# A change to a kernel

A Trainium2 kernel in raw Bass. Each change is traced through the code before it is run; then its result is given, and at the end why.

## The inputs

From the reference program:

~~~python
D_MODEL = 1024
BATCH = 1
SEQ = 512
DEPTH = 1
HEAD_DIM = 64
PLE_DIM = 256
RMS_EPS = 1e-6
DIL_HEADS = 8
DIL_PATTERNS = ((128, 1), (512, 4), (2048, 16))
DIL_BLOCK = 128
NSA_HEADS = 8
NSA_KV_HEADS = 2
CMP_BLOCK = 32
CMP_STRIDE = 16
CMP_HIDDEN = 256
SLC_BLOCK = 64
SLC_TOP_N = 16
SLC_FORCE = 1e9
WIN_SIZE = 512
WIN_BLOCK = 128
NSA_Q_CHUNK = 64
N_EXPERTS = 64
TOP_K = 8
N_GROUPS = 8
TOP_GROUPS = 4
EXPERT_HIDDEN = 256
SHARED_HIDDEN = 256
ROUTED_SCALE = 2.5
MOE_BLOCK = 256
A_WIDTH = DIL_HEADS * HEAD_DIM
B_WIDTH = NSA_HEADS * HEAD_DIM
KV_WIDTH = NSA_KV_HEADS * HEAD_DIM
IN_SIZES = (A_WIDTH, A_WIDTH, A_WIDTH, B_WIDTH, KV_WIDTH, KV_WIDTH, KV_WIDTH, KV_WIDTH, KV_WIDTH, KV_WIDTH, 3 * NSA_HEADS, D_MODEL, D_MODEL)
IN_COLS = sum(IN_SIZES)
kernel_name = "hybrid_dilated_nsa_moe_block"
~~~

The reference program's inputs, by name, type and shape:

~~~text
x: float32 [1, 512, 1024]
p: float32 [1, 1, 512, 256]
g_mix: float32 [1, 1024]
w_in: float32 [1, 1024, 4888]
cmp_pos_k: float32 [1, 32, 64]
cmp_w1_k: float32 [1, 2048, 256]
cmp_b1_k: float32 [1, 256]
cmp_w2_k: float32 [1, 256, 64]
cmp_pos_v: float32 [1, 32, 64]
cmp_w1_v: float32 [1, 2048, 256]
cmp_b1_v: float32 [1, 256]
cmp_w2_v: float32 [1, 256, 64]
w_branch_a: float32 [1, 512, 1024]
w_branch_b: float32 [1, 512, 1024]
w_out: float32 [1, 1024, 1024]
g_ffn: float32 [1, 1024]
w_router: float32 [1, 1024, 64]
router_bias: float32 [1, 64]
w_gate: float32 [1, 64, 1024, 256]
w_up: float32 [1, 64, 1024, 256]
w_down: float32 [1, 64, 256, 1024]
ws_gate: float32 [1, 1024, 256]
ws_up: float32 [1, 1024, 256]
ws_down: float32 [1, 256, 1024]
g_ple: float32 [1, 1024]
w_ple_gate: float32 [1, 1024, 1024]
w_ple: float32 [1, 256, 1024]
g_final: float32 [1024]
~~~

## The kernel

This version passes the check below. Parts that the changes do not touch are left out, as marked.

~~~python
from contextlib import ExitStack
import numpy as np
import concourse.bass as bass
from concourse import mybir
F32 = mybir.dt.float32
F32R = mybir.dt.float32r
I32 = mybir.dt.int32
BF16 = mybir.dt.bfloat16
ALU = mybir.AluOpType
ACT = mybir.ActivationFunctionType
AX_X = mybir.AxisListType.X
P = 128
S = 512
D = 1024
NT = S // P
# ... lines 16 to 56 left out
def layouts(inputs):
# ... lines 58 to 60 left out
    for name, c in PIECES:
        cols = list(range(c, c + DH)) + list(range(c + 4 * DH, c + 5 * DH)) if name in TWO_PARTS else slice(c, c + P)
# ... lines 63 to 121 left out
def build(nc, a, dbg=None):
# ... lines 123 to 128 left out
    with ctx:
# ... lines 130 to 176 left out
        PIECE = {n: i for i, (n, _) in enumerate(pieces)}
# ... lines 178 to 182 left out
        for n, b_ in enumerate(buf_of):
# ... lines 184 to 186 left out
        for n, (name, _) in enumerate(pieces):
# ... lines 188 to 196 left out
        for n, (name, _) in enumerate(pieces):
# ... lines 198 to 258 left out
        last_unit = {p_: max(i for i, u in enumerate(units) if u["pair"] == p_) for p_ in range(8)}
        first_unit = {p_: min(i for i, u in enumerate(units) if u["pair"] == p_) for p_ in range(8)}
# ... lines 261 to 274 left out
        for f, v in enumerate(products):
# ... lines 276 to 280 left out
        for f, v in enumerate(products):
# ... lines 282 to 369 left out
        def front_tensor(pe):
            def part(f, j):
# ... lines 372 to 375 left out
                if v[0] == "wide":
# ... lines 377 to 379 left out
                    for k in range(2 * j, 2 * j + 2):
                        for i, (zx, zw) in enumerate(PASSES):
                            last = nc.tensor.matmul(out[:, :], w6_hl[:, slot_at[n], zw, k, :], x_hl[:, zx, k, :],
                                                    start=k + i == 0, stop=k == KD - 1 and i == 2)
                elif v[0] == "rows":
# ... lines 385 to 388 left out
                    for k in range(4 * (j % 2), 4 * (j % 2) + 4):
                        for i, (zx, zw) in enumerate(PASSES):
                            last = nc.tensor.matmul(out[:, (t % 2) * 256:(t % 2) * 256 + 256], x_hl[:, zx, k, t * P:(t + 1) * P],
                                                    w6_hl[:, slot_at[n]:slot_at[n] + 2, zw, k, :], start=k + i == 0, stop=k == KD - 1 and i == 2)
                else:
                    if j == 0:
                        pe.wait_ge(s_hg, 2)
                    for k in range(2 * j, 2 * j + 2):
                        for i, (zx, zw) in enumerate(PASSES):
# ... lines 398 to 737 left out
            if len(dims) == 3:
                return v.rearrange("p (a b c) -> p a b c", a=dims[0], b=dims[1])
            return v
        full = lambda r: [(r, 0, 128, 0)]
        trio = lambda a_, b_, c_: [[(v, row, 32, row) for row in (0, 32, 64)] + [(c_, 96, 32, 32 * i)] for i, v in enumerate((a_, b_))]
        pair_of = lambda a_, b_: [(a_, 0, 64, 0), (b_, 64, 64, 0)]
        UNITS = "TPPPPTTTTTTTTTTPTTPTTFTT"
        members = [r for r in range(NFULL + 2 * NTRIO) if r != BIGGEST]
        steps, n_full, n_trio, next_small = [], 0, 0, NFULL + 2 * NTRIO
        for u in UNITS:
            if u == "F":
                steps.append(full(BIGGEST + n_full))
                n_full += 1
            elif u == "P":
                steps.append(pair_of(next_small, next_small + 1))
                next_small += 2
            else:
                steps += trio(members[2 * n_trio], members[2 * n_trio + 1], next_small)
                n_trio += 1
                next_small += 1
        assert (n_full, n_trio, next_small) == (NFULL, NTRIO, NE)
        NS = len(steps)
        LEAD = 8
        GROUPS = [list(range(g, min(g + 4, NS))) for g in range(0, NS, 4)]
        first_step, last_step = {}, {}
        for s, u in enumerate(steps):
            for r, _, _, _ in u:
                first_step.setdefault(r, s)
                last_step[r] = s
        load_order = list(range(NPRE)) + sorted((r for r in first_step if r >= NPRE), key=lambda r: (first_step[r], steps[first_step[r]].index([v for v in steps[first_step[r]] if v[0] == r][0])))
        BUFFER = [1, 2, 3, 5, 0, 4]
        IN_HALVES = (4, 5)
        HALF_STEPS = 4
        slot_of, landed_at, landed_gu, before, holder = {}, {}, {}, {}, {}
        for x, r in enumerate(load_order):
            v = x if x < NSLOT else min(holder, key=lambda i: (last_step[holder[i]], i))
            if v in holder:
                before[r] = holder[v]
            landed_at[r] = 16 + (landed_at[before[r]] if r in before else 0)
            landed_gu[r] = (32 if x in IN_HALVES or r in before and last_step[before[r]] < HALF_STEPS else 16) + (landed_gu[before[r]] if r in before else 0)
            slot_of[r], holder[v] = BUFFER[v], r
        loads = sorted([(last_step[before[r]], 0, x, "gate_up") for x, r in enumerate(load_order) if r in before]
                       + [(last_step[before[r]] + 1, 1, x, "down") for x, r in enumerate(load_order) if r in before])
        posm = wk(NE * NT, NE, NT)
        LIST = 6
        tokw = wk(NE * NT * LIST // 2).bitcast(BF16).rearrange("p (c t e) -> p c t e", c=LIST, t=NT)
        wts = wk(NS)
        idx = wk(NS).bitcast(I32)
        dst = wk(NS).bitcast(I32)
        etab = wk(NOV).bitcast(I32)
        ntot = wk(1).bitcast(I32)
        q128 = wk(NOV)
        order = wk(NE).bitcast(I32)
        onehot = wk(NT * CAP // 2).bitcast(BF16).rearrange("p (a b) -> p a b", a=NT)
        listed, place4 = wk(4 * LIST, 4, LIST), wk(4)
        sg, hid = wk(EH), wk(EH)
        hT = wk(2 * CAP, 2, CAP)
        at_moe = at[0]
        assert at_moe <= WORK - 3072, at_moe
        onehot_too = work[:, at_moe + NT * NE:at_moe + NT * NE + NT * CAP // 2].bitcast(BF16).rearrange("p (a b) -> p a b", a=NT)
        sco, sel, selm, rep, wn, pos1 = (wk(NT * NE, NT, NE) for _ in range(6))
        wk16 = lambda n: wk(n // 2).bitcast(BF16)
        mask, smask = (wk16(NT * NE).rearrange("p (a b) -> p a b", a=NT) for _ in range(2))
        ones16, tri16, ident16 = (wk16(P) for _ in range(3))
        above, perm16, e_col16 = wk16(NE), wk16(NE), wk16(2)
        g8 = wk(NT * NG * 8, NT * NG, 8)
        gs, gm, gneg, rank = (wk(NT * NG, NT, NG) for _ in range(4))
        m8 = wk(NT * 8, NT, 8)
        wsum = wk(NT)
        cnt_sb = wk(P)
        keys, perm = (wk(NE) for _ in range(2))
        own_key, my_rank = wk(1), wk(1)
        wnT = wk(NT * P, NT, P)
        maskT = wk16(NT * P).rearrange("p (a b) -> p a b", a=NT)
        assert at[0] <= WORK, at[0]
        tile = C["slot"][:, 0:NOV]
        big = gateT[:, KD + 4:KD + 8, :].rearrange("p a b -> p (a b)")
        pair = big[:, 0:NT * NG * NG].rearrange("p (t a b) -> p t a b", t=NT, a=NG)
        pair2 = big[:, 256:256 + NT * NG * NG].rearrange("p (t a b) -> p t a b", t=NT, a=NG)
        shid = sb("shared_hidden", G0 + 6144, [P, NT, EH])
# ... lines 818 to 825 stand in the diff
        beyond, novT = small[:, 128:384], small[:, 384:512]
        ovs, nov, oven, rank2, rank3 = (small[:, o:o + n] for o, n in ((512, NE), (576, NE), (128, NE), (192, NOV), (224, NOV)))
        gu_at = [X0, X0 + 6144, X0 + 12288, R0, G0, Y0]
        down_at = [X0 + 4096, X0 + 10240, X0 + 16384, R0 + 4096, G0 + 4096, K0 + WORK - 3072]
        raw = [sb(f"gate_up{b}", o, [P, 2, 2048])[:, :, :] for b, o in enumerate(gu_at)]
        Wd = [sb(f"down{b}", o, [P, 2, D])[:, :, :] for b, o in enumerate(down_at)]
        osb_t = sb("rows_out", G0 + 6144, [P, 2, D])
        osb = [osb_t[:, b, :] for b in range(2)]
        xgT = sb("xgT", K0 + WORK - 1024, [P, KD, CAP])[:, :, :]
        xg_t = sb("xg", X0 + 18432, [P, 2, D])
        xg = [xg_t[:, b, :] for b in range(2)]
        cn = ("gu_half sig merged_pe merged mt_hi mt_lo wo_done h_done ms rr xn stored xt_done xt_dve xt_act r_done listing_pe listing_act listing_dve listing_pool "
              "gu_done silu hid hT_pe hT dn_done dn_out tables").split()
        M = {n: sem("m_" + n) for n in cn}
        LISTING = {}
        for engine, done in (("pe", "counts maskT_pe wnT_pe sorted sorted_too pos_pe before_pe offs_pe"), ("act", "sco maskT wnT part0 part1 part2"),
                             ("pool", "rest0 rest1"), ("dve", "mask wn cnt_sb perm perm32 smask order over_pe over")):
            for n, name in enumerate(done.split()):
                LISTING[name] = (M["listing_" + engine], n + 1)
        s_ws, s_wr, s_g2, s_wsd = sem("s_ws"), sem("s_wr"), sem("s_g2"), sem("s_wsd")
        s_raw = [sem(f"s_raw{b}") for b in range(NSLOT)]
        s_wd = [sem(f"s_wd{b}") for b in range(NSLOT)]
        xg_f = [sem(f"s_xg{b}") for b in range(2)]
        stored = [sem(f"s_stored{b}") for b in range(2)]
        dn = "oh list idx xt_pe x_in gu silu hid hT_pe hT dn o_dve o_act".split()
        E = {n: sem("e_" + n) for n in dn}
        s_xz = sem("s_xz")
        BL, BX, BH, BT2, BO = 0, (1, 2), 3, 4, (5, 6)
        def hot_of(s):
            return onehot_too if s in (1, 3) else onehot
        def weight_part(c):
            return tokw[:, 3 + c, :, :]
        def list_products(s, out):
            for r, row, n, _ in steps[s]:
                rows = slice(row, row + n)
                for t in range(NT):
                    last = nc.tensor.matmul(out[rows, :], hot_of(s)[:, t, rows], tokw[:, :, t, r], start=t == 0, stop=t == NT - 1)
            last.then_inc(E["list"], 1)
        def one_hot(dve, s):
            if s >= 2:
                dve.wait_ge(E["list"], s if s > 4 else s - 1)
            pieces = []
            for r, row, n, at_ in steps[s]:
                if pieces and pieces[-1][0] == r:
                    pieces[-1][2] += n
                else:
                    pieces.append([r, row, n, at_])
            for r, row, n, at_ in pieces:
                last = nc.vector.tensor_tensor(hot_of(s)[:, :, row:row + n], C["slot"][:, at_:at_ + n].unsqueeze(1).to_broadcast([P, NT, n]),
                                               posm[:, r, :].unsqueeze(2).to_broadcast([P, NT, n]), ALU.is_equal)
            last.then_inc(E["oh"], 1)
        def take_lists(dve, g, src):
            n, to = len(GROUPS[g]), slice(GROUPS[g][0], GROUPS[g][-1] + 1)
            dve.wait_ge(E["list"], to.stop)
            nc.vector.tensor_copy(listed[:, 0:n, :], src[:, 0:LIST * n].rearrange("p (s c) -> p s c", s=n))
            dve.drain()
            nc.vector.scalar_tensor_tensor(out=place4[:, 0:n], in0=listed[:, 0:n, 0], scalar=float(S), in1=listed[:, 0:n, 1], op0=ALU.add, op1=ALU.add)
            nc.vector.tensor_tensor(listed[:, 0:n, 3], listed[:, 0:n, 3], listed[:, 0:n, 4], ALU.add)
            dve.drain()
            nc.vector.tensor_copy(idx[:, to], place4[:, 0:n])
            nc.vector.scalar_tensor_tensor(out=dst[:, to], in0=place4[:, 0:n], scalar=8.0, in1=listed[:, 0:n, 2], op0=ALU.mult, op1=ALU.add)
            nc.vector.tensor_tensor(wts[:, to], listed[:, 0:n, 3], listed[:, 0:n, 5], ALU.add).then_inc(E["idx"], 1)
        def gather(pool, s):
            if s >= 2:
                pool.wait_ge(E["xt_pe"], 2 * (s - 2) + 2)
            pool.wait_ge(E["idx"], s // 4 + 1)
            nc.gpsimd.indirect_dma_start(out=xg[s % 2], out_offset=None, in_=xn2_d,
                                         in_offset=bass.IndirectOffsetOnAxis(ap=idx[:, s:s + 1], axis=0),
                                         bounds_check=S - 1, oob_is_err=False).then_inc(xg_f[s % 2], 16)
        def load_gate_up(sp, e, r):
            sp.dma_start(raw[slot_of[r]].rearrange("p i n -> p (i n)"), a["w_gate_up"][e]).then_inc(s_raw[slot_of[r]], 16)
        def load_down(sp, e, r):
            sp.dma_start(Wd[slot_of[r]], a["w_down"][0].rearrange("e (p c) n -> e p c n", c=2)[e]).then_inc(s_wd[slot_of[r]], 16)
        def middle_sync(sp):
            for j in range(2, KD):
                load_piece(sp, WO_PIECE + j)
            sp.wait_ge(M["merged"], KD)
            sp.dma_start(wr, chunks(a["w_router"][0])).then_inc(s_wr, 16)
            sp.dma_start(rb, a["router_bias"][0].partition_broadcast(P)).then_inc(s_wr, 16)
            sp.dma_start(gbc2, a["g_ffn"][0].partition_broadcast(P)).then_inc(s_g2, 16)
# ... lines 906 to 946 left out
        def shared_down(pe, t, i, b):
            n = shared_order.index((t, i, b))
# ... lines 949 to 957 left out
        def shared_out(dve, t, i, b):
            dve.wait_ge(M["dn_done"], shared_order.index((t, i, b)) + 1)
# ... lines 960 to 963 left out
        def middle_tensor(pe):
# ... lines 965 to 972 left out
            for m in range(1, KD):
# ... lines 974 to 976 left out
                for i in range(2):
                    for k in range(4 * i, 4 * i + 4):
                        for j, (zx, zw) in enumerate(PASSES):
# ... lines 980 to 982 left out
            def out_proj(t, q, chunks_=range(KD)):
                lo = (2, 4, 0, 2)[q]
                for k in chunks_:
                    for i, (zx, zw) in enumerate(PASSES):
# ... lines 987 to 1295 left out
        def tables_before(dve, g):
            js = slice(16 * g, min(16 * g + 16, NOV))
            n = js.stop - js.start
            cmp_ = jcmp[:, 0:n, :]
            nc.vector.tensor_tensor(cmp_, oven.unsqueeze(1).to_broadcast([P, n, NE]),
                                    tile[:, js].unsqueeze(2).to_broadcast([P, n, NE]), ALU.is_le)
            dve.drain()
            nc.vector.tensor_reduce(rank2[:, js], cmp_, axis=AX_X, op=ALU.add)
            dve.drain()
            nc.vector.tensor_tensor(cmp_, cmp_, nov.unsqueeze(1).to_broadcast([P, n, NE]), ALU.mult)
            dve.drain()
            nc.vector.tensor_reduce(rank3[:, js], cmp_, axis=AX_X, op=ALU.add)
            dve.drain()
# ... lines 1309 to 1324 left out
        x3 = [sb(f"x3_{b}", o, [P, 2, KD, P], F32R) for b, o in enumerate((down6[5], gu6[0]))]
# ... lines 1326 to 1335 left out
        wg_lo = [sb(f"w_gate_lo{k}", o, [P, D], F32R)[:, :] for k, o in enumerate(wg_at)]
        hi_at = [gu6[3] + D * k for k in range(4)] + [down6[3] + D * k for k in range(2)] + [gu6[1] + D * (2 + k) for k in range(2)]
        wg_hi = [sb(f"w_gate_hi{k}", o, [P, D], F32R)[:, :] for k, o in enumerate(hi_at)]
        ring = [sb(f"rows{b}", o, [P, 4, D]) for b, o in enumerate((gu6[4], X0 + 16384, K0 + WORK - 4096, G0 + 4096))]
# ... lines 1340 to 1388 left out
        def experts_sync(sp):
# ... lines 1390 to 1407 left out
            sp.wait_ge(E["list"], 4)
# ... lines 1409 to 1439 left out
            x_of = {x: last_step[r] for x, r in enumerate(load_order)}
# ... lines 1441 to 1458 left out
                if s + 2 < NS:
                    gather(pool, s + 2)
                if s:
                    scatter(s - 1)
            scatter(NS - 1)
        def experts_tensor(pe):
            def move_rows(s):
                pe.wait_ge(xg_f[s % 2], 16 * (s // 2) + 16)
                for half in range(2):
                    gathered_transposes(half, xg[s % 2], E)
            def list_rows(n):
                pe.wait_ge(E["oh"], n + 1)
                o = LIST * (n % 8)
                list_products(n, bank[BL][:, o:o + LIST])
            def down(s):
                pe.wait_ge(E["hT"], s + 1)
                for r, _, _, _ in steps[s]:
                    if first_step[r] == s:
                        pe.wait_ge(s_wd[slot_of[r]], landed_at[r])
                if s:
                    pe.wait_ge(E["o_dve"], s)
                    pe.wait_ge(E["o_act"], s)
                step_down_products(s)
            pe.wait_ge(M["hid"], 3)
            move_rows(0)
            for t in range(2, NT):
                shared_transposes(pe, t)
            pe.wait_ge(M["hT"], 2)
            for s in range(NS):
                pe.wait_ge(E["x_in"], 2 * s + 2)
                for r, _, _, _ in steps[s]:
                    if first_step[r] == s:
                        pe.wait_ge(s_raw[slot_of[r]], landed_gu[r])
                behind_first, behind_turned, behind_rows, behind_shared = lists_in(s)
                gate_up_products(s)
                for n in behind_first + behind_turned:
                    list_rows(n)
                if s + 1 < NS:
                    move_rows(s + 1)
                for n in behind_rows:
                    list_rows(n)
                for v in shared_in.get(s, []):
                    shared_down(pe, *v)
                for n in behind_shared:
                    list_rows(n)
                if s == NS - 1:
                    pe.wait_ge(s_prow, 16)
                    for c in range(2):
                        for t in range(NT):
                            last = nc.tensor.transpose(bank[BX[c]][:, t * P:(t + 1) * P], prow[:, t, c * P:(c + 1) * P], ident)
                    last.then_inc(T["turned"], 1)
                if s:
                    down(s - 1)
                pe.wait_ge(E["hid"], s + 1)
                hidden_transposes(E)
            down(NS - 1)
        def experts_vector(dve):
            def rows_in(s):
                dve.wait_ge(E["xt_pe"], 2 * s + 2)
                nc.vector.tensor_copy(xgT[:, 4:8, :], psv(BX[1], 4, P)).then_inc(E["x_in"], 1)
            def rows_out(s):
                dve.wait_ge(E["dn"], s + 1)
                if s >= 2:
                    dve.wait_ge(stored[s % 2], 16 * (s // 2))
                nc.vector.tensor_scalar(osb[s % 2][:, 0:512], bank[BO[0]][:, :], wts[:, s:s + 1], None, ALU.mult).then_inc(E["o_dve"], 1)
            rows_in(0)
            for s in range(NS):
                if s == 1:
                    take_lists(dve, 1, bank[BL][:, 4 * LIST:8 * LIST])
                for n in [n for part in lists_in(s) for n in part]:
                    one_hot(dve, n)
                n = s + LEAD
                dve.wait_ge(E["silu"], s + 1)
                nc.vector.tensor_tensor(hid, sg, bank[BH][:, EH:2 * EH], ALU.mult).then_inc(E["hid"], 1)
                if s + 1 < NS:
                    rows_in(s + 1)
                if s >= 2 and n < NS and n == GROUPS[n // 4][-1]:
                    o = 4 * LIST * (n // 4 % 2)
                    take_lists(dve, n // 4, bank[BL][:, o:o + 4 * LIST])
                if s:
# ... lines 1539 to 1547 stand in the diff
            rows_out(NS - 1)
        def experts_scalar(act):
            def rows_in(s):
                act.wait_ge(E["xt_pe"], 2 * s + 1)
                nc.scalar.copy(xgT[:, 0:4, :], psv(BX[0], 4, P)).then_inc(E["x_in"], 1)
            def rows_out(s):
                act.wait_ge(E["dn"], s + 1)
                if s >= 2:
                    act.wait_ge(stored[s % 2], 16 * (s // 2))
                nc.scalar.activation(osb[s % 2][:, 512:1024], bank[BO[1]][:, :], ACT.Copy, scale=wts[:, s:s + 1]).then_inc(E["o_act"], 1)
            def round_gate(k):
                act.wait_ge(s_wg[2 if k >= 6 else k // 4], 16)
                nc.scalar.activation(wg_hi[k], wg_raw[k], ACT.Copy, scale=gpk[:, k:k + 1]).then_inc(T["w_hi"], 1)
            rows_in(0)
            for t in range(2, NT):
                shared_turned(act, t)
            for s in range(NS):
                act.wait_ge(E["gu"], s + 1)
                nc.scalar.activation(sg, bank[BH][:, 0:EH], ACT.Silu).then_inc(E["silu"], 1)
                if s + 1 < NS:
                    rows_in(s + 1)
                if s:
                    rows_out(s - 1)
                act.wait_ge(E["hT_pe"], s + 1)
                nc.scalar.copy(hT, psv(BT2, 2, P)).then_inc(E["hT"], 1)
            act.wait_ge(s_gpk, 16)
            act.wait_ge(E["gu"], x_last + 1)
            for k in (6, 7):
                round_gate(k)
            act.wait_ge(T["turned"], 1)
            for c in range(2):
                nc.scalar.copy(pTt[:, c, :], bank[BX[c]][:, :]).then_inc(T["turned_sb"], 1)
            rows_out(NS - 1)
            act.wait_ge(E["dn"], NS - 1)
            for k in range(6):
                round_gate(k)
        V = {n: sem("v_" + n) for n in "dve pe xg gate_up silu down stored".split()}
        OH, IDX, XT_IN, HID, HT_IN, O_ACT = range(1, 7)
        LISTED, XT_OUT, GU, HT_OUT, DN = 1, 3, 4, 5, 6
        for n in ("xt_pe", "hT_pe", "dn"):
            V[n] = V["pe"]
        s_tick2, s_tick3, s_tick5 = sem("s_tick2"), sem("s_tick3"), sem("s_tick5")
        slotq, w_v, idx_v, dst_v = sg[:, 0:CAP], sg[:, CAP:CAP + 1], sg[:, CAP + 1:CAP + 2].bitcast(I32), sg[:, CAP + 2:CAP + 3].bitcast(I32)
        listed1, place1 = listed[:, 0, :], place4[:, 0:2]
        wgu = gate_up[last6[4]]
        def overflow_sync(sp):
            sp.wait_ge(M["tables"], 2)
            more = sp.value_load(ntot[0:1, 0:1], min_val=0, max_val=NOV)
            with sp.If(more > 0):
                sp.wait_ge(E["gu"], NS)
                sp.wait_ge(E["dn"], NS)
                with sp.Fori(0, more) as j:
                    r = sp.value_load(etab[0:1, bass.ds(j, 1)], min_val=0, max_val=NE - 1)
                    e = sp.value_load(order[0:1, bass.ds(r, 1)], min_val=0, max_val=NE - 1)
                    sp.dma_start(raw[last6[4]].rearrange("p i n -> p (i n)"), a["w_gate_up"][e]).then_inc(V["gate_up"], 16)
                    sp.dma_start(Wd[last6[4]], a["w_down"][0].rearrange("e (p c) n -> e p c n", c=2)[e]).then_inc(V["down"], 16)
                    sp.wait_ge(V["stored"], 16 * j + 16)
                    sp.sem_inc(s_tick3, 1)
        def overflow_gpsimd(pool):
            pool.wait_ge(M["tables"], 2)
            more = pool.value_load(ntot[0:1, 0:1], min_val=0, max_val=NOV)
            with pool.If(more > 0):
                for b in range(2):
                    pool.wait_ge(stored[b], 16 * ((NS + 1 - b) // 2))
                with pool.Fori(0, more) as j:
                    pool.wait_ge(V["dve"], 6 * j + IDX)
                    pool.sem_inc(s_tick2, 1)
                    pool.indirect_dma_start(out=xg[0], out_offset=None, in_=xn2_d,
                                            in_offset=bass.IndirectOffsetOnAxis(ap=idx_v, axis=0),
                                            bounds_check=S - 1, oob_is_err=False).then_inc(V["xg"], 16)
                    pool.wait_ge(V["dve"], 6 * j + O_ACT)
                    pool.sem_inc(s_tick2, 1)
                    pool.indirect_dma_start(out=rows_d, out_offset=bass.IndirectOffsetOnAxis(ap=dst_v, axis=0),
                                            in_=osb[0], in_offset=None, bounds_check=8 * S - 1, oob_is_err=False).then_inc(V["stored"], 16)
                    pool.wait_ge(V["stored"], 16 * j + 16)
        def overflow_tensor(pe):
            pe.wait_ge(M["tables"], 2)
            more = pe.value_load(ntot[0:1, 0:1], min_val=0, max_val=NOV)
            with pe.If(more > 0):
                pe.wait_ge(E["o_dve"], NS)
# ... lines 1628 to 1650 left out
        def overflow_vector(dve):
            dve.wait_ge(M["tables"], 2)
            more = dve.value_load(ntot[0:1, 0:1], min_val=0, max_val=NOV)
            with dve.If(more > 0):
                dve.wait_ge(E["list"], NS)
# ... lines 1656 to 1737 left out
        def tail_tensor(pe):
# ... lines 1739 to 1759 left out
            def gate_part(t, i, js):
# ... lines 1761 to 1764 left out
                for k in js:
                    if i == 0 and k % 4 == 0:
                        pe.wait_ge(T["x_lo"], 2 * t + k // 4 + 1)
                    for n, (zx, zw) in enumerate(PASSES):
# ... lines 1769 to 1942 left out
~~~

## The check

Each version is built for the chip and then run in the instruction-level simulator with its race detector on. The run must end, and the outputs must be finite and agree with the reference within bounds. A version can fail by a data race, a semaphore race, a deadlock, NaN or inf, wrong values, a read of memory that it has not written, or a refusal by the build. The simulator fills memory that was never written with NaN and refuses most reads of bytes that still belong to an earlier tile.

## Change 1, to the kernel above

~~~diff
--- before.py
+++ after.py
@@ -818,8 +818,9 @@
         shT = [sb(f"shared_hT{t}", o, [P, 2, P]) for t, o in enumerate((G0 + 7168, place["mfull"][0], place["mfull"][0] + 256, N0))]
         wsd = [sb("w_shared_down0", K0 + (at_moe + 7) // 8 * 8, [P, D]), sb("w_shared_down1", place["dist"][0], [P, D])]
         assert at_moe + 8 + D <= WORK - 3072
-        shared_in = {s: [(s // 2, s % 2, 7)] for s in range(2 * NT)}
-        shared_order = [v for s in range(2 * NT) for v in shared_in[s]]
+        SHARED_STEPS = range(20, 20 + 2 * NT)
+        shared_in = {s: [(i // 2, i % 2, 7)] for i, s in enumerate(SHARED_STEPS)}
+        shared_order = [v for s in SHARED_STEPS for v in shared_in[s]]
         LISTS_IN = {0: ([4], [5], [6], [7]), 1: ([8], [], [9], [])}
         lists_in = lambda s: LISTS_IN.get(s, ([], [], [s + LEAD] if s + LEAD < NS else [], []))
         jcmp = sb("overflow_ends", place["dist"][0], [P, 16, NE])[:, :, :]
@@ -1539,9 +1540,9 @@
                     rows_out(s - 1)
                 for v in shared_in.get(s, []):
                     shared_out(dve, *v)
-                if s in (9, 10):
-                    tables_before(dve, s - 9)
-                if s == 11:
+                if s in (29, 30):
+                    tables_before(dve, s - 29)
+                if s == 31:
                     tables_of_rows(dve)
             for n in range(2):
                 rest_of_gate(n)
~~~

### Trace

1. Hunk 1 moves the shared-expert down products. `shared_in` had keys 0..7 and now has keys 20..27, with the same values (i // 2, i % 2, 7) and the same `shared_order`. It touches shT[0..3], wsd[0..1], bank 7, M["dn_done"] and M["dn_out"]. Hunk 2 moves `tables_before` from s = 9, 10 to 29, 30 and `tables_of_rows` from 11 to 31. It touches jcmp, rank2, rank3 and M["tables"].

2. Do the new keys fall inside the loop? UNITS holds 17 T, 6 P and 1 F. A T adds two steps, so NS = 34 + 6 + 1 = 41. Steps 20..27 and 29..31 all occur, on the Tensor queue and the Vector queue alike. Eight calls remain, in the same order, so `shared_order.index` still gives 0..7. Nothing is dropped.

3. jcmp lies at place["dist"][0] with 16 * 64 = 1024 words, and wsd[1] starts there with D = 1024 words. Would the tables now overwrite wsd[1] too soon? The Vector queue issues shared_out for the last product at s = 27, behind `dve.wait_ge(M["dn_done"], shared_order.index((t, i, b)) + 1)`, which is 8. `tables_before` comes at s = 29. The distance of two steps is kept, and the overwrite follows the last product.

4. wsd[0] starts at K0 plus at_moe rounded up to 8, and ends no later than K0 + WORK - 3072 by the assert. The down buffer begins at that bound. onehot_too is inside wsd[0]'s span, but `hot_of` uses it only for steps 1 and 3, and the sync queue has `sp.wait_ge(E["list"], 4)`. Later lists use onehot. No printed expert-loop buffer takes wsd[0] before step 27.

5. shT[0] is at G0 + 7168, shape [P, 2, P], so words G0+7168 to G0+7424. `osb_t = sb("rows_out", G0 + 6144, [P, 2, D])` puts osb[0] at G0+6144..7168 and osb[1] at G0+7168..8192. shT[0] is therefore exactly osb[1][:, 0:256]. Who writes those bytes, and when?

6. `rows_out(s - 1)` on the Vector engine writes `osb[s % 2][:, 0:512]`. rows_out(0) at s = 1 writes osb[0]; rows_out(1) at s = 2 writes osb[1], over all of shT[0]. In the earlier version t = 0 was used at steps 0 and 1. rows_out(1) waits E["dn"] >= 2, which comes from down(1), issued by the Tensor queue at step 2 after both of those products. The alias was safe there.

7. Now t = 0 is used at steps 20 and 21. By then odd rows_out calls 1, 3, ..., 17 have replaced the bytes. Does anything refill shT[0]? The expert loop's Tensor code runs `shared_transposes` for t in range(2, NT) only, before the loop; the scalar loop copies t = 2, 3. No printed line restores t = 0. The body of shared_down is left out, but its buffer for token tile t is named per t, and the layout gives tile 0 no other place.

8. Is this an unordered access instead? Before step 20, down(18) waits E["o_dve"] >= 18, so rows_out(17) has finished. rows_out(19) waits E["dn"] >= 20, from down(19), issued after shared_down at step 20. The first bad read is ordered on both sides.

9. At step 21, list_rows(29) waits E["oh"] >= 30. one_hot(29) is issued on the Vector queue at s = 21, behind rows_out(19) at s = 20. The Trainium skill states that queue is strict FIFO, and take_lists likewise signals three writes by the last one's increment. The second read sees rows_out(19), and rows_out(21) waits for down(21). Neither read races by the printed lines.

10. What do the bytes hold? rows_out stores the bank times wts: finite scaled expert outputs, written memory of the same float size. shared_down multiplies them by the shared weights as if they were transposed hidden values. Token tile 0 (tokens 0..127) then receives a wrong shared contribution in both column halves.

11. shT[1] and shT[2] in place["mfull"], shT[3] at N0, and the tail's prefetches are partly in left-out lines; whether any lands there before step 27 cannot be settled. The overflow branches wait M["tables"], which step 31 still raises before the loop ends.

12. Weighing: the lost contents of shT[0] are certain on every schedule, ordered and finite. A race from an unseen early prefetch is only possible. The forecast is that the run ends and the comparison fails for the first 128 tokens.

Verdict before the run: it gives wrong values (chance of passing: 4 in 100).

### Result

The version read memory that it had not written, or went out of bounds.

~~~text
RuntimeError: Attempt to read data for sbuf tensor sb_shared_hT0_65 (id: 23) accessed memory that's potentially conflicting with
  - sb_rows_out_84 (line 133, 
~~~

## Trying a fix

Steps 5 to 7 found it: sb_shared_hT0_65 (id 23) is read after sb_rows_out_84 took its bytes; the message is cut after "(line 133,". Step 20 starts the faulty `SHARED_STEPS`. A repair must read tile 0 before rows_out(1); no spare place is printed, so only its two products return.

~~~diff
--- before.py
+++ after.py
@@ -819,5 +819,5 @@
         wsd = [sb("w_shared_down0", K0 + (at_moe + 7) // 8 * 8, [P, D]), sb("w_shared_down1", place["dist"][0], [P, D])]
         assert at_moe + 8 + D <= WORK - 3072
-        SHARED_STEPS = range(20, 20 + 2 * NT)
+        SHARED_STEPS = [0, 1] + list(range(22, 20 + 2 * NT))
         shared_in = {s: [(i // 2, i % 2, 7)] for i, s in enumerate(SHARED_STEPS)}
         shared_order = [v for s in SHARED_STEPS for v in shared_in[s]]
~~~

Tile 0 is read at steps 0 and 1, and rows_out(1) waits for down(1), issued behind both reads. Six products stay at 22 to 27; eight calls keep their order, so the counts of M["dn_done"] hold. The remaining risk is a left-out prefetch into shT[1..3] or wsd[1], or into jcmp, whose use stays late; the refusal at step 20 could have hidden it. No such printed writer makes passing more likely. Chance of passing: 70 in 100.

The patched version passed the check.

The run confirms that moving the two tile 0 products to steps 0 and 1 cures the fault; the patched version was not run on a chip. It gives up the delay for two of eight products. The body of `shared_down` and the increment of `E["dn"]` stand in left-out lines, so the argument for the patch rests on the printed order of the calls and on the run. The later tables ran only together with this, so that hunk is not proven alone. "A repair must read tile 0 before rows_out(1)" is too strong: moving shT[0] to bytes free through step 21 would also do.

## Why change 1 failed

The rule is the check's own: the simulator "refuses most reads of bytes that still belong to an earlier tile", this one among them, so it stops before any value is compared. Before the change both reads were issued ahead of down(1), for whose increment rows_out(1) waits. A chip would be harmed: by the code's addresses the shared hidden values are gone, and the products would use scaled expert rows.

The trace in hindsight. Step 10 went wrong in classing the fault: "written memory of the same float size" assumed that overwritten bytes are simply read as numbers. shT[0] and rows_out are separate `sb(...)` tensors over the same words, so the check's sentence on earlier tiles decided for a refused read. Step 12 repeated the slip with "the run ends".

Step 11 left the other shT buffers open; the patched version reads tiles 1 to 3 at steps 22 to 27 and passes.

To carry over. When a change delays reads of a buffer that shares addresses with another named tensor, find the other tensor's first write to the shared bytes after the old read point; if it comes before the new read and nothing writes the buffer again in between, this simulator refuses most such reads, and where it does no wrong value is ever compared.
